# A change to a kernel

A Trainium2 kernel in raw Bass. Each change is traced through the code before it is run; then its result is given, and at the end why.

## The inputs

From the reference program:

~~~python
D_MODEL = 1024
BATCH = 1
SEQ = 512
DEPTH = 1
GRID_W = 64
CTX_LEN = 256
NA_HEADS = 8
NA_HEAD_DIM = 64
NA_WIDTH = NA_HEADS * NA_HEAD_DIM
NA_KH = 8
NA_KW = 16
NA_QB_W = 16
NA_KB_W = NA_QB_W + NA_KW
NA_NCB = GRID_W // NA_QB_W
HG_HEADS = 4
HG_DK = 128
HG_WIDTH = HG_HEADS * HG_DK
HG_CHUNK = 64
MIX_WIDTH = NA_WIDTH + HG_WIDTH
IN_COLS = 3 * NA_WIDTH + 5 * HG_WIDTH
PEER_HEADS = 8
PEER_NKEYS = 128
PEER_EXPERTS = PEER_NKEYS * PEER_NKEYS
PEER_TOPK = 16
PEER_DQ = 256
PEER_BLOCK = 128
N_MOD = 6
EPS = 1e-6
DEPTH_2 = 2
N_MEM = 256
HEAD_DIM = 64
N_MEM_HEADS = 4
MEM_WIDTH = N_MEM_HEADS * HEAD_DIM
CONV_WIDTH = D_MODEL - MEM_WIDTH
CONV_K = 3
N_Q_HEADS = CONV_WIDTH // HEAD_DIM
N_KV_HEADS = 4
GROUP = N_Q_HEADS // N_KV_HEADS
Q_WIDTH = N_Q_HEADS * HEAD_DIM
KV_WIDTH = N_KV_HEADS * HEAD_DIM
A_PROJ = 3 * CONV_WIDTH + MEM_WIDTH
B_PROJ = Q_WIDTH + MEM_WIDTH
WINDOW = 128
BLOCK = 128
REL_BUCKETS = 32
REL_MAX_DIST = 128
N_A = DEPTH_2 // 2
N_B = DEPTH_2 - N_A
def setup_inputs(seed=0):
    out = dict(first_inputs(seed))
    for name, value in second_inputs(seed + 1).items():
        if name != "x":
            out[name + "_2"] = value
    return out
def setup_inputs(seed=0):
    import zlib
    import numpy as np
    out = dict(_drawn_inputs(seed))
    spreads = {}
    factors = {'b_mod': 3.397,
     'norm1': 3.205,
     'na_rpb': 8.0,
     'hg_lb': 3.259,
     'hg_norm': 4.134,
     'kv_norm_2': 6.553,
     'b_sinks_2': 8.0,
     'mem_norm_2': 8.0}
    for name, (base, spread) in spreads.items():
        noise = np.random.default_rng([zlib.crc32(name.encode()), seed]).standard_normal(out[name].shape)
        drawn = base * np.exp(spread * noise) if base else spread * noise
        out[name] = jnp.asarray(drawn.astype(out[name].dtype))
    for name, factor in factors.items():
        out[name] = (out[name] * factor).astype(out[name].dtype)
    return out
~~~

## The kernel

This version passes the check below. Parts that the changes do not touch are left out, as marked.

~~~python
from contextlib import ExitStack
import math
import numpy as np
import concourse.bass as bass
from concourse import mybir
from concourse.alu_op_type import AluOpType as ALU
ACT = mybir.ActivationFunctionType
AX = mybir.AxisListType
F32 = mybir.dt.float32
F32R = mybir.dt.float32r
U32 = mybir.dt.uint32
ds = bass.ds
P = 128
D, T, L, MEM = 1024, 512, 256, 256
KC = D // P
TT, LT = T // P, L // P
# ... lines 17 to 26 left out
PE_H, NKEYS, TOPK = 8, 128, 16
# ... lines 28 to 39 left out
SMALL_AT = [(sum(SMALL_WIDTHS[:n]), w) for n, w in enumerate(SMALL_WIDTHS)]
SMALL = sum(SMALL_WIDTHS)
def bucket_starts():
    half = BUCKETS // 2
# ... lines 44 to 48 left out
class Chain:
    def __init__(self, engine, sem):
        self.engine, self.sem, self.done, self.turn = engine, sem, 0, 0
# ... lines 52 to 56 left out
        self.before, self.per, self.turn, self.done = self.done, per, i * per + self.done, 0
# ... lines 58 to 60 left out
def program(nc, io, out):
# ... lines 62 to 73 left out
    ps = whole.enter_context(nc.psum_tensor("ps", [P, 8, 512], F32))
    const = sb("const", [P, SMALL])
    ident, ones, vA, vB, sinks, pick, eps = [const[:, at:at + n] for at, n in SMALL_AT]
# ... lines 77 to 94 left out
        sp.nop(nofuse=True)
# ... lines 96 to 117 left out
        sp.nop(nofuse=True)
# ... lines 119 to 142 left out
    def product(pe, parts, u, t, bank, hi, lo, n=KC, chunk_in=None):
# ... lines 144 to 222 left out
    with front:
# ... lines 224 to 233 left out
        def three_pass(pe, bank, u, hi, lo, arrived=None):
# ... lines 235 to 244 left out
        with ExitStack() as local:
# ... lines 246 to 271 left out
            scored, logits, exps, probs, turned, pT_ready, weighed, pair_out = (sem("na_scored"), sem("na_logits"), sem("na_exps"), sem("na_probs"),
# ... lines 273 to 310 left out
            with nc.Block() as block:
# ... lines 312 to 349 left out
                def _(pe):
# ... lines 351 to 406 left out
                    def weigh(n):
                        r, b = n // BLOCKS, n % BLOCKS
                        if b == 0:
                            pe.wait_ge(staged, turn_of[r, VT2] + 1)
                            if r:
                                pe.wait_ge(pair_out, r)
                        pe.wait_ge(pT_ready, 2 * n + 2)
                        for t in range(KEYS // P):
                            tile = 2 * b + t if t < 2 else 2 * BLOCKS + t - 2
                            for h in range(2):
                                hp = slice(DH * h, DH * h + DH)
                                mm = pe.matmul(ps[hp, 6, b * P:(b + 1) * P], v[:, r % 2, tile, hp], pT[:, n % 2, h, t * P:(t + 1) * P],
                                               start=t == 0, stop=t == KEYS // P - 1)
                        mm.then_inc(weighed, 1)
# ... lines 421 to 567 left out
                def _(dve):
# ... lines 569 to 604 left out
                    for a in range(2):
                        last = dve.tensor_tensor(mod[:, 0:2 * KC, a], ps[:, 7, 0:4 * M_FIRST].rearrange("p (m a) -> p m a", a=2)[:, :, a],
# ... lines 607 to 609 left out
                    for a in range(2):
                        last = dve.scalar_tensor_tensor(gain1[:, :, a], mod[:, KC:2 * KC, a], 1.0, vA[:, ROWS_A["norm1"]:ROWS_A["norm1"] + KC], ALU.add, ALU.mult)
# ... lines 612 to 632 left out
        with ExitStack() as local:
# ... lines 634 to 645 left out
            key = q_key[:, T:].rearrange("p (d t) -> p d t", d=2)
# ... lines 647 to 664 left out
            args, exps, cuts, leveled, rects = stage_sem("hg_args"), stage_sem("hg_exps"), stage_sem("hg_cuts"), stage_sem("hg_leveled"), stage_sem("hg_rects")
# ... lines 666 to 678 left out
            GROUPS = (range(0, 4), range(4, LEVELS))
# ... lines 680 to 689 left out
            with nc.Block() as block:
# ... lines 691 to 898 left out
                def _(dve):
# ... lines 900 to 922 left out
                    def cut_args(i, d, g):
                        for l in GROUPS[g]:
# ... lines 925 to 930 left out
                            last = dve.tensor_tensor(ok, wide, bk, ALU.subtract)
                        last.then_inc(args, 1)
                    def cut_parts(i, d, g):
                        dve.wait_ge(exps, 8 * i + 4 * d + 3 + g)
                        for l in GROUPS[g]:
# ... lines 936 to 940 left out
                            last = dve.tensor_tensor(x, x, both(q_key, l, q_at, k0 + k_at), ALU.mult)
                        last.then_inc(cuts, 1)
                    def decayed(i, d):
                        dve.wait_ge(exps, 8 * i + 4 * d + 1)
                        dve.tensor_tensor(kd[d], kd[d], key[:, d, :], ALU.mult).then_inc(kd_ready, 1)
                        dve.wait_ge(exps, 8 * i + 4 * d + 2)
# ... lines 947 to 979 left out
                    for i in range(HG_H):
# ... lines 981 to 1015 left out
                        dve.tensor_reduce(block_, masked[:, :, :, :, :].rearrange("p c d l t -> p c t (d l)"), AX.X, ALU.add).then_inc(reduced, 1)
# ... lines 1017 to 1026 left out
    def residual_block(name, n, tiles, pieces, gate, prefetched=SPLIT, again=None):
        per, turns_ = SPLIT, n // SPLIT
        with ExitStack() as local:
            parts = split_buffers(local, name)
            sqr = sb(f"{name}_sqr", [P, 2, T], on=local)
            with nc.Block() as block:
# ... lines 1033 to 1066 left out
                def _(dve):
                    def add(u, i):
                        projected(dve, u, i)
                        x = xT[:, ds(i * per + u, 1), :].rearrange("p a t -> p (a t)")
                        if gate is None:
                            dve.tensor_tensor(x, ps[:, u, :], x, ALU.add).then_inc(evacuated[u], 1)
                        else:
                            dve.scalar_tensor_tensor(x, ps[:, u, :], gate(i * per + u), x, ALU.mult, ALU.add).then_inc(evacuated[u], 1)
# ... lines 1075 to 1088 left out
    class Memory:
        def __init__(self, on):
            self.sq = sb("mem_sq", [P, 4, T], on=on)
            self.r = sb("mem_r", [P, MEM], on=on)
            self.x_in, self.mem_in, self.squared, self.summed, self.rooted = [sem(f"mem_{x}") for x in ("x_in", "in", "squared", "summed", "rooted")]
        def load(self, sp):
            sp.dma_start(xT[:, :, :], io["x"].rearrange("p (k t) -> p k t", t=T)).then_inc(self.x_in, 16)
            sp.dma_start(memT[:, :, :], io["mem"].rearrange("p (k t) -> p k t", t=MEM)).then_inc(self.mem_in, 16)
        def square(self, act):
            act.wait_ge(self.mem_in, 16)
            for g in range(4):
                act.activation(self.sq[:, g, :], memT[:, 2 * g:2 * g + 2, :].rearrange("p k n -> p (k n)"), ACT.Square).then_inc(self.squared, 1)
# ... lines 1101 to 1124 left out
    RING = 14
    HK = PE_H * TOPK
    GROUPS = 4
    PER = P // GROUPS
    ROUND = PER // 8
    ROUNDS, TOKENS = PER // ROUND, GROUPS * ROUND
    PITCH = PER - ROUND
    ring = sb("pe_ring", [P, RING, D], on=local)
    htok = sb("pe_htok", [P, TT, D], on=local)
    spot = sb("pe_spot", [P, 2, GROUPS, (ROUND + 1) * PER - ROUND], on=local)
    idx = sb("pe_idx", [P, TT, HK], U32, on=local)
    idxf = sb("pe_idxf", [P, 2, HK], on=local)
    vidx = sb("pe_vidx", [P, 2, P], U32, on=local)
    g = sb("pe_g", [P, TT, HK], on=local)
    dots = sb("pe_dots", [P, 2, HK], on=local)
    wgt = sb("pe_wgt", [P, 2, HK], on=local)
    PAIR = 2
    soft = sb("pe_soft", [P, PAIR, TOPK], on=local)
    total = sb("pe_total", [P, PAIR], on=local)
    iota16 = sb("pe_iota16", [P, TOPK], on=local)
    HT = T // 2
    work = sb("la_work", [P, 10 * HT], on=local)
# ... lines 1147 to 1153 stand in the diff
        return nc.alloc_sbuf_tensor_at(name, shape, dt, offset=where[holder] + 4 * at)
    qT = within("la_w_hi", "pe_qT", 0, [P, 2, T])
    keysT = within("la_w_hi", "pe_keysT", 2 * T, [P, 2, 2, NKEYS])
    cand = within("la_w_hi", "pe_cand", 3 * T, [P, PAIR, TOPK, TOPK])
    match = within("la_w_hi", "pe_match", 4 * T, [P, 2, PAIR * TOPK, TOPK])
    top, itopf, placef = [within("la_w_hi", f"pe_{x}", 6 * T + n * 64, [P, 2, PAIR, TOPK]) for n, x in enumerate(("top", "itopf", "placef"))]
    itop, place = [within("la_w_hi", f"pe_{x}", 6 * T + n * 64, [P, 2, PAIR, TOPK], U32) for n, x in ((3, "itop"), (4, "place"))]
    picked = within("la_w_hi", "pe_picked", 6 * T + 5 * 64, [P, 2, PAIR * TOPK])
# ... lines 1162 to 1175 left out
    gated = sb("la_gated", [P, 2 + HT], on=local)
# ... lines 1177 to 1183 left out
    land = [sem(f"pe_land{k}") for k in range(RING)]
    keys_in, q_ready, scored, s_ready, h_turned, h_left, mem_left, iota_in = (sem("pe_keys_in"), sem("pe_q_ready"), sem("pe_scored"), sem("pe_s_ready"),
                                                                      sem("pe_h_turned"), sem("pe_h_left"), sem("pe_mem_left"), sem("pe_iota_in"))
    soft_arg, soft_exp, idx_ready, pe_v, vidx_turned, vidx_ready = (sem("pe_soft_arg"), sem("pe_soft_exp"), sem("pe_idx_ready"), sem("pe_chain"),
                                                              sem("pe_vidx_turned"), sem("pe_vidx_ready"))
    dot_done, gelu_done, wgt_done, wgt_turned, spot_ready, v_used = (sem("pe_dot_done"), sem("pe_gelu_done"), sem("pe_wgt_done"), sem("pe_wgt_turned"),
                                                               sem("pe_spot_ready"), sem("pe_v_used"))
    y_out, y_turned, y_added, y_squared, y_summed = sem("pe_y_out"), sem("pe_y_turned"), sem("pe_y_added"), sem("pe_y_squared"), sem("pe_y_summed")
# ... lines 1192 to 1197 left out
    at_first, at_scored, at_logits, at_exps, at_probs, at_turned, at_pT, at_weighed = [sem(f"at_{x}") for x in
                                                                            ("first", "scored", "logits", "exps", "probs", "turned", "pT", "weighed")]
    o_ready, o_stored, la_v, la_a = sem("la_o_ready"), sem("la_o_stored"), sem("la_v_chain"), sem("la_a_chain")
# ... lines 1201 to 1254 stand in the diff
        def rest(self):
            self.until(1e9)
    CT = CONV // P
# ... lines 1258 to 1260 left out
    for at, group in enumerate(FF_GROUPS):
        FF_STEPS += [("in", f) for f in group[at > 0:]]
# ... lines 1263 to 1277 left out
        at = n % PRODUCTS
# ... lines 1279 to 1288 left out
    for at in range(PRODUCTS):
        BANK.append(4 + at % BANKS)
    for at in range(PRODUCTS):
# ... lines 1292 to 1329 left out
    with nc.Block() as block:
        @block.sync
        def _(sp):
            def load_keys(h):
                if h >= 2:
                    sp.wait_ge(scored, h - 1)
                sp.dma_start(keysT[:, h % 2, :, :], io["keys"][h * P:(h + 1) * P, :].rearrange("p (s k) -> p s k", s=2)).then_inc(keys_in, 16)
            load_keys(0)
            sp.dma_start(iota16[:, :], io["const_iota16"]).then_inc(iota_in, 16)
# ... lines 1339 to 1369 left out
            for p in range(2):
# ... lines 1371 to 1374 left out
                for i in range(CT):
                    for c in (i, 2 * CT + i, CT + i):
                        tile(n, io["a_in"], c * P)
# ... lines 1378 to 1381 left out
                for j in range(KC):
                    tile(n, io["a_out"], j * P)
                    n += 1
# ... lines 1385 to 1392 stand in the diff
                    tile(n, io["b_q"] if kind == "q" else io["w_kv"], (i + 2 * (kind == "v")) * P)
                    n += 1
                if p == 0:
                    sp.wait_ge(st_used, AT_KV)
                    sp.nop(nofuse=True)
                    sp.dma_start(biases[0][:, :, :], io["swa_bias"].rearrange("p (h n) -> p h n", h=SWA_H)).then_inc(bias_in, 16)
                for j in range(KC):
                    tile(n, io["b_out"], j * P)
# ... lines 1401 to 1404 left out
            sp.wait_ge(o_stored, 16 * 2 * KC)
        @block.gpsimd
        def _(pool):
# ... lines 1408 to 1414 stand in the diff
                    if j % TOPK == 0:
# ... lines 1416 to 1421 stand in the diff
                    pool.nop(nofuse=True)
                    at = token(j)
                    pool.indirect_dma_start(ring[:, n % RING, :], None, io["v"], bass.IndirectOffsetOnAxis(vidx[:, t % 2, at:at + 1], 0)).then_inc(land[n % RING], 16)
        @block.tensor
        def _(pe):
            def route(h):
# ... lines 1428 to 1438 left out
                for side in range(2):
                    pe.wait_ge(q_ready, 2 * h + side + 1)
                    for t in range(TT):
                        mm = pe.matmul(ps[:, 6 + side, t * P:(t + 1) * P], qT[:, side, t * P:(t + 1) * P], keysT[:, h % 2, side, :], start=True, stop=True)
                mm.then_inc(scored, 1)
            def turn_indices(t):
# ... lines 1445 to 1451 stand in the diff
                if t:
                    pe.wait_ge(spot_ready, ROUNDS * t)
                if t == 2:
                    pe.wait_ge(rooted, 1)
                pe.transpose(ps[:, 3, HT + P:2 * HT], wgt[:, t % 2, :], ident[:, :]).then_inc(wgt_turned, 1)
            def sum_v(t, j):
                if j == 0 and t:
                    pe.wait_ge(y_out, t)
                if j % TOKENS == 0:
                    pe.wait_ge(spot_ready, ROUNDS * t + j // TOKENS + 1)
                n, at = TURN["v", t, j], token(j)
                pe.wait_ge(land[n % RING], 16 * (n // RING + 1))
                grp, i = at // PER, at % PER
                lo = PER * (i % ROUND) + PITCH - ROUND * (i // ROUND)
                for half in range(2):
                    mm = pe.matmul(ps[PER * grp:PER * grp + PER, half, :], spot[:, j // TOKENS % 2, grp, lo:lo + PER],
# ... lines 1468 to 1486 stand in the diff
                mm.then_inc(y_summed, 1)
            def sums_beside():
# ... lines 1489 to 1511 stand in the diff
                    pe.wait_ge(st_free[BANK[n]], FREED[n])
            def part(n, i, k, hi, lo, first, last):
# ... lines 1514 to 1523 left out
            def opening(n, hi, lo, beside, arrived, order=None, chunks=range(KC), held=None):
# ... lines 1525 to 1534 left out
                for u in range(BANKS):
                    if u in begun:
                        part(n + u, order[-1], chunks[order[-1]], hi, lo, False, True).then_inc(st_used, 1)
# ... lines 1538 to 1545 left out
            def all_free(n, banks):
                for bank in banks:
                    if bank in BANK[:n]:
                        pe.wait_ge(st_free[bank], BANK[:n].count(bank))
# ... lines 1550 to 1607 left out
            def attend(p, block_, n, beside):
                steps = attention(p, block_, n)
# ... lines 1610 to 1653 left out
            def half(p, beside):
                n = p * PRODUCTS
                if p:
                    pe.wait_ge(y_added, 2 * TT)
# ... lines 1658 to 1660 left out
                steps = attention(p, 0, n)
# ... lines 1662 to 1676 left out
                steps, first = attention(p, 1, n), True
# ... lines 1678 to 1713 left out
            pe.wait_ge(h_left, TT)
            for n in range(len(mem_tiles)):
                u, bank = n % 4, ps[:, n // 2, n % 2 * MEM:(n % 2 + 1) * MEM]
# ... lines 1717 to 1728 left out
            turn_indices(0)
            for t in range(2):
                turn_weights(t)
                for j in range(P):
# ... lines 1733 to 1747 stand in the diff
        @block.scalar
        def _(act):
            link = Chain(act, la_a)
            def route(h):
# ... lines 1752 to 1757 left out
                for side in range(2):
                    for t in range(TT):
                        last = act.activation(s_of[t][:, h, side, :], ps[:, 6 + side, t * P:(t + 1) * P], ACT.Copy)
                last.then_inc(s_ready, 1)
            def exps(t, u):
# ... lines 1763 to 1773 stand in the diff
                    act.wait_ge(v_used, t * P + (r - 1) * TOKENS)
                if r == ROUNDS - 1 and t < 2:
                    act.wait_ge(vidx_ready, t + 2)
                act.activation(spot[:, r % 2, :, PITCH:PITCH + (PER + 1) * (ROUND - 1) + 1:PER + 1],
                               ps[:, 3, HT + P:2 * HT].rearrange("p (g i) -> p g i", g=GROUPS)[:, :, r * ROUND:(r + 1) * ROUND], ACT.Copy).then_inc(spot_ready, 1)
            def leave(t):
                act.wait_ge(v_used, (t + 1) * P)
                if t:
                    act.wait_ge(y_summed, t)
# ... lines 1783 to 1810 stand in the diff
                    return
                act.wait_ge(st_landed[n % RAW], 16 * (n // RAW + 1))
                if n >= SPLIT:
                    act.wait_ge(st_used, n - SPLIT + 1)
                else:
                    routed(act, TT - 1, PE_H - 1)
                nk = chunks_of(n)
                act.activation(parts_hi[:, n % SPLIT, 0:nk, :], raw(n, nk), ACT.Copy).then_inc(st_hi, 1)
            def root(p, norm):
                cols = slice(p * HT, (p + 1) * HT)
                bank, e = (ps[:, 3, 0:HT], 0) if norm < 0 else (ps[:, 7, 0:HT], 1)
                if norm < 0:
                    act.wait_ge(y_summed, 2 * p + 2)
# ... lines 1824 to 1828 left out
                act.activation(rstd[:, cols], rstd[:, cols], ACT.Exp, scale=-0.5).then_inc(rooted, 1)
# ... lines 1830 to 1872 left out
            def attend(p, block_, beside):
                steps = attention(p, block_)
# ... lines 1875 to 1910 left out
            def half(p, beside):
# ... lines 1912 to 1924 left out
                steps = attention(p, 0)
# ... lines 1926 to 1951 left out
                steps = attention(p, 1)
                act.wait_ge(st_used, n)
                for i, (kind, _) in enumerate(QKV[p]):
# ... lines 1955 to 1962 left out
                    if p and i >= BANKS:
                        if i == BANKS + 4:
                            act.wait_ge(st_used, n - 1 - i + QKV[p].index(("v", 1)) + 1)
# ... lines 1966 to 1976 left out
            for t in range(TT):
                act.wait_ge(h_turned, t + 1)
                act.activation(htok[:, t, :], ps[:, 2 * (t % 2):2 * (t % 2) + 2, :].rearrange("p b n -> p (b n)"), ACT.Copy).then_inc(h_left, 1)
# ... lines 1980 to 1982 left out
            for u in range(2, len(UNITS[0])):
                for h in UNITS[0][u]:
                    route(h)
                exps(0, u)
# ... lines 1987 to 1990 left out
            gelu(0)
            place_weights(0, 0)
# ... lines 1993 to 2020 stand in the diff
            exps(3, 2)
# ... lines 2022 to 2028 stand in the diff
        @block.vector
        def _(dve):
# ... lines 2031 to 2070 left out
            def experts(t, u, heads):
                n = len(heads)
                cols = slice(heads[0] * TOPK, (heads[-1] + 1) * TOPK)
# ... lines 2074 to 2076 left out
                for side in range(2):
                    last = dve.tensor_tensor(match[:, side, 0:n * TOPK, :], placef[:, side, 0:n, :].rearrange("p t k -> p (t k)").unsqueeze(2).broadcast_to([P, n * TOPK, TOPK]),
                                             iota16[:, :].unsqueeze(1).broadcast_to([P, n * TOPK, TOPK]), ALU.is_equal)
                link(last)
                for side in range(2):
                    m4 = match[:, side, 0:n * TOPK, :].rearrange("p (t k) a -> p t k a", t=n)
                    last = dve.tensor_tensor(m4, m4, itopf[:, side, 0:n, :].unsqueeze(2).broadcast_to([P, n, TOPK, TOPK]), ALU.mult)
                link(last)
# ... lines 2085 to 2094 stand in the diff
                link(dve.tensor_tensor(g[:, t, cols].rearrange("p (t k) -> p t k", t=n), soft[:, 0:n, :], total[:, 0:n].unsqueeze(2).broadcast_to([P, n, TOPK]), ALU.mult))
            def choose(t, u):
                best_keys(t, UNITS[t][u])
                best_pairs(len(UNITS[t][u]))
                experts(t, u, UNITS[t][u])
            def dot(t, j):
                n = TURN["u", t, j]
                dve.wait_ge(land[n % RING], 16 * (n // RING + 1))
                dve.tensor_tensor_reduce(ring[:, n % RING, :], ring[:, n % RING, :], htok[:, t, :], 1.0, 0.0, ALU.mult, ALU.add, dots[:, t % 2, j:j + 1]).then_inc(dot_done, 1)
            def token_indices(t):
                dve.wait_ge(vidx_turned, t + 1)
# ... lines 2106 to 2114 stand in the diff
                    kk = half * (KC // 2) + k
                    x = xT[:, kk, t * P:(t + 1) * P]
# ... lines 2117 to 2139 stand in the diff
                    return
                nk = chunks_of(n)
                dve.wait_ge(st_hi, n + 1)
# ... lines 2143 to 2154 left out
            def add_x(p, n, k):
                dve.wait_ge(st_used, n + 1)
                x = xT[:, k, p * HT:(p + 1) * HT]
                dve.tensor_tensor(x, slot(n), x, ALU.add).then_inc(freed(n), 1)
            def attention(p, block_):
                units, base = units_of(p, block_), unit_base(p, block_)
                s_att, out_bank, bias = s_atts[p], out_banks[p], biases[p]
                def logits(u):
# ... lines 2163 to 2167 left out
                    bank = score_bank(p, u).rearrange("p (b n) -> p b n", b=2)
# ... lines 2169 to 2202 left out
            def attend(p, block_, beside):
                steps = attention(p, block_)
# ... lines 2205 to 2251 left out
                        chunk_lo(p, 1 + 2 * block_, j - 1, gain_at)
                chunk_lo(p, 1 + 2 * block_, KC - 1, gain_at)
            def half(p, beside):
                n = p * PRODUCTS
                r = rstd[:, p * HT:(p + 1) * HT]
                if p == 0:
# ... lines 2258 to 2269 stand in the diff
                    beside()
                    scaled(p, n, q_of(pr), DH ** -0.5)
                    split_lo(n + SPLIT)
# ... lines 2273 to 2276 left out
                steps = attention(p, 0)
# ... lines 2278 to 2315 left out
                steps = attention(p, 1)
# ... lines 2317 to 2345 left out
            choose(0, 0)
            dve.wait_ge(h_left, TT)
            for u, heads in enumerate(UNITS[0]):
                if u + 1 < len(UNITS[0]):
# ... lines 2350 to 2397 stand in the diff
def constants():
    c = {}
    s, t = np.arange(P)[:, None] % 32, np.arange(32)[None, :]
    pairs = np.zeros((P, 2, LEVELS - 1, 32), np.float32)
    for n in range(2, LEVELS):
        half = CH >> (n + 1)
# ... lines 2404 to 2414 left out
def tiled(w, n=P):
    rows, cols = w.shape
# ... lines 2417 to 2421 left out
    at = []
# ... lines 2423 to 2428 left out
    at = np.asarray(at).reshape(3, NA_H // 2, 2, P, NA_KH * 2 * NA_KW).transpose(1, 3, 2, 0, 4)
# ... lines 2430 to 2436 left out
    at = np.stack([np.where(inside, bucket * SWA_H + h, rel.size) for h in range(SWA_H)], 1)
# ... lines 2438 to 2466 left out
def kernel(**inputs):
# ... lines 2468 to 2470 left out
    arrays, io = {}, {}
    for name, a in layout(inputs).items():
        arrays[f"in_{name}"] = a
        io[name] = nc.dram_tensor(f"in_{name}", a.shape, mybir.dt.from_np(a.dtype), kind="ExternalInput").ap()
# ... lines 2475 to 2478 left out
~~~

## The check

Each version is built for the chip and then run in the instruction-level simulator with its race detector on. The run must end, and the outputs must be finite and agree with the reference within bounds. A version can fail by a data race, a semaphore race, a deadlock, NaN or inf, wrong values, a read of memory that it has not written, or a refusal by the build. The simulator fills memory that was never written with NaN and refuses most reads of bytes that still belong to an earlier tile.

## Change 1, to the kernel above

~~~diff
--- before.py
+++ after.py
@@ -1147,7 +1147,7 @@
     flat = lambda x: x.rearrange("p a n -> p (a n)")
     s_of = [x.rearrange("p (h s n) -> p h s n", h=PE_H, s=2) for x in
             (work[:, 0:2 * D], flat(yT[:, 0:4, :]), flat(yT[:, 4:8, :]), wring[:, 4 * D:6 * D])]
-    ytok = htok[:, 0, :]
+    ytok, y_part = htok[:, 0, :], [htok[:, 2, :], htok[:, 3, :]]
     RAW, BANKS = 5, 3
     parts_hi = sb("la_w_hi", [P, SPLIT, KC, P], F32R, on=local)
     def within(holder, name, at, shape, dt=F32):
@@ -1201,54 +1201,76 @@
     mem_tiles = [(layer * 4 + side * 2 + pair) * P for side in range(2) for layer in range(2) for pair in range(2)]
     UNITS = [[[0], [1], [2, 3], [4, 5], [6, 7]]] + [[[0, 1], [2, 3], [4, 5], [6, 7]]] * (TT - 1)
     COUNTED = [sum(len(u) for u in UNITS[:t]) for t in range(TT + 1)]
-    FIRST_V, AHEAD, STEP, LAG = 12, 14, 3, 5
-    EARLY = (P - FIRST_V) // 2
-    TURN_AT, SUM_AT, SQUARES_AT = 84, (16, 32), 60
+    UNIT_U = 2 * TOPK
+    GROUPS_U, GROUP_U, GROUP_V = 7, 8, 10
+    EARLY, HEAD = GROUPS_U * GROUP_U, 12
+    AHEAD, STEP, LAG = 14, 3, 5
+    TURN_AT, SUM_AT, SQUARES_AT = (108, 84), (16, 32), 60
     def gathers():
+        v_next = P - 4 * (UNIT_U // 2 + 12)
         for j in range(P):
             yield "u", 0, j
+        for j in range(v_next):
+            yield "v", 0, j
         for j in range(P):
-            yield "v", 0, j
-            if j >= FIRST_V:
-                yield "u", 1, j - FIRST_V
-        for j in range(P - FIRST_V, P):
             yield "u", 1, j
-        for j in range(P):
+            if j % 2:
+                yield "v", 0, v_next
+                v_next += 1
+            if j % UNIT_U == UNIT_U - 1:
+                for k in range(v_next, v_next + 12):
+                    yield "v", 0, k
+                v_next += 12
+        v_next = P - GROUPS_U * (GROUP_U + GROUP_V)
+        for j in range(v_next):
             yield "v", 1, j
-            if j >= FIRST_V and j % 2:
-                yield "u", 2, (j - FIRST_V) // 2
+        for j in range(EARLY):
+            yield "u", 2, j
+            yield "v", 1, v_next
+            v_next += 1
+            if j % GROUP_U == GROUP_U - 1:
+                for k in range(v_next, v_next + GROUP_V):
+                    yield "v", 1, k
+                v_next += GROUP_V
         for j in range(EARLY, P):
             yield "u", 2, j
         for j in range(AHEAD):
             yield "u", 3, j
-        for j in range(P):
-            yield "v", 2, j
-            if j + AHEAD < P:
-                yield "u", 3, j + AHEAD
-        for j in range(P):
-            yield "v", 3, j
+        v_next = 0
+        for k in range(AHEAD, 2 * P):
+            while v_next < P and 8 * v_next <= 5 * (k - AHEAD):
+                yield "v", 2, v_next
+                v_next += 1
+            if k < P:
+                yield "u", 3, k
+            else:
+                yield "w", 3, k - P
     ORDER = list(gathers())
     TURN = {gather: n for n, gather in enumerate(ORDER)}
+    assert len(TURN) == 2 * TT * P
     def used_at(kind, t, j):
-        return TURN[kind, t, j] - TURN["u", 2, EARLY] + LAG
+        return TURN[kind, t, j] - TURN["u", 2, EARLY + HEAD] + LAG
     DOTTED = [used_at("u", t, HK - 1) for t in range(TT)]
-    def sum_at(t, j):
-        return used_at("v", t, j) + (2 * STEP if t == 3 else 0)
-    SUMMED = sum_at(3, P - 1)
-    LAST = SUMMED + 6 * STEP
+    HALF_DOTTED = used_at("u", 3, HK // 2 - 1)
+    SUMMED = [used_at("v", 2, P - 1), used_at("w", 3, P - 1)]
+    LAST = SUMMED[1] + 5 * STEP
     def token(j):
         return PER * (j % GROUPS) + j // GROUPS
     def sum_bank(t, half):
-        return 0 if (t, half) == (TT - 1, 1) else 2
+        return 0 if t >= 2 and half else 2
     def routed(eng, t, h):
         eng.wait_ge(idx_ready, COUNTED[t] + [h in u for u in UNITS[t]].index(True) + 1)
     class Beside:
-        def __init__(self, steps=iter(())):
-            self.steps, self.tick = steps, 0
-            self.next = next(steps, None)
+        def __init__(self, *lines):
+            self.tick, self.lines = 0, [[next(steps), steps] for steps in lines]
         def until(self, at):
-            while self.next is not None and self.next <= at:
-                self.next = next(self.steps, None)
+            while self.lines:
+                line = min(self.lines, key=lambda x: x[0])
+                if line[0] > at:
+                    return
+                line[0] = next(line[1], None)
+                if line[0] is None:
+                    self.lines.remove(line)
         def __call__(self, share=1):
             self.tick += share
             self.until(self.tick * LAST / TICKS)
@@ -1385,8 +1407,8 @@
                 ff_tiles(n, 0)
                 n += N_FF
                 if p:
-                    sp.wait_ge(v_used, TT * P)
-                    sp.wait_ge(dot_done, TT * HK)
+                    sp.wait_ge(v_used, (TT - 1) * P)
+                    sp.wait_ge(dot_done, (TT + 1) * HK)
                     sp.nop(nofuse=True)
                     sp.dma_start(biases[1], io["swa_bias"].rearrange("p (h n) -> p h n", h=SWA_H)).then_inc(bias_in, 16)
                 for kind, i in QKV[p]:
@@ -1408,7 +1430,10 @@
             def slot_free(n):
                 if n >= RING:
                     kind, t, j = ORDER[n - RING]
-                    pool.wait_ge(dot_done if kind == "u" else v_used, t * P + j + 1)
+                    if kind == "v":
+                        pool.wait_ge(v_used, t * P + j + 1)
+                    else:
+                        pool.wait_ge(dot_done, (t + (kind == "w")) * HK + j + 1)
             for n, (kind, t, j) in enumerate(gathers()):
                 slot_free(n)
                 if kind == "u":
@@ -1416,6 +1441,9 @@
                         routed(pool, t, j // TOPK)
                     pool.nop(nofuse=True)
                     pool.indirect_dma_start(ring[:, n % RING, :], None, io["u"], bass.IndirectOffsetOnAxis(idx[:, t, j:j + 1], 0)).then_inc(land[n % RING], 16)
+                elif kind == "w":
+                    pool.nop(nofuse=True)
+                    pool.indirect_dma_start(ring[:, n % RING, :], None, io["v"], bass.IndirectOffsetOnAxis(idx[:, t, j:j + 1], 0)).then_inc(land[n % RING], 16)
                 else:
                     if j == 0:
                         pool.wait_ge(vidx_ready, t + 1)
@@ -1445,7 +1473,7 @@
                 routed(pe, t, PE_H - 1)
                 if t:
                     pe.wait_ge(vidx_ready, t)
-                    pe.wait_ge(spot_ready, ROUNDS * min(t, 2) - (t < 3))
+                    pe.wait_ge(spot_ready, ROUNDS * t - 1)
                 pe.transpose(ps[:, 3, HT:HT + P], idxf[:, t % 2, :], ident[:, :]).then_inc(vidx_turned, 1)
             def turn_weights(t):
                 pe.wait_ge(wgt_done, t + 1)
@@ -1468,19 +1496,26 @@
                                    ring[:, n % RING, half * 512:(half + 1) * 512], start=i == 0, stop=i == PER - 1)
                 mm.then_inc(v_used, 1)
             def turn_sum(t, half):
-                pe.wait_ge(y_out, t + 1)
                 bank = sum_bank(t, half)
-                if bank == 2 and (t or half):
-                    pe.wait_ge(y_added, 2 * t + half)
+                if t < 3:
+                    pe.wait_ge(y_out, t + 1)
+                else:
+                    pe.wait_ge(dot_done, (TT + 1) * HK)
+                if t or half:
+                    pe.wait_ge(y_added, 2 * t + (half if t < 2 else 0))
                 for k in range(KC // 2):
                     at = (half * (KC // 2) + k) * P
-                    mm = pe.transpose(ps[:, bank, k * P:(k + 1) * P], ytok[:, at:at + P], ident[:, :])
+                    if t < 3:
+                        mm = pe.transpose(ps[:, bank, k * P:(k + 1) * P], ytok[:, at:at + P], ident[:, :])
+                    else:
+                        pe.matmul(ps[:, bank, k * P:(k + 1) * P], y_part[0][:, at:at + P], ident[:, :], start=True, stop=False)
+                        mm = pe.matmul(ps[:, bank, k * P:(k + 1) * P], y_part[1][:, at:at + P], ident[:, :], start=False, stop=True)
                 mm.then_inc(y_turned, 1)
             def add_squares(t):
                 pe.wait_ge(y_squared, t + 1)
                 if t == 1:
-                    pe.wait_ge(vidx_ready, TT)
-                if t % 2 == 0:
+                    pe.wait_ge(vidx_ready, TT - 1)
+                if t == 0:
                     pe.wait_ge(spot_ready, ROUNDS * (t + 1) + SQUARES_AT // TOKENS + 2)
                 for k in range(KC):
                     mm = pe.matmul(ps[:, 3, t % 2 * P:(t % 2 + 1) * P], ones[:, :], ytok[:, k * P:(k + 1) * P], start=k == 0, stop=k == KC - 1)
@@ -1489,23 +1524,15 @@
                 yield DOTTED[2] + 3 * STEP
                 turn_weights(2)
                 for j in range(P):
-                    if sum_at(2, j) > DOTTED[3] + 3 * STEP >= sum_at(2, j - 1):
-                        yield DOTTED[3] + 3 * STEP
-                        turn_weights(3)
-                    yield sum_at(2, j)
+                    yield used_at("v", 2, j)
                     sum_v(2, j)
-                for j in range(P):
-                    yield sum_at(3, j)
-                    sum_v(3, j)
-                    if j in SUM_AT:
-                        turn_sum(2, SUM_AT.index(j))
-                    if j == SQUARES_AT:
-                        add_squares(2)
-                yield SUMMED + 2 * STEP
-                turn_sum(3, 0)
-                turn_sum(3, 1)
-                yield SUMMED + 5 * STEP
-                add_squares(3)
+            def turns_beside():
+                for t in (2, 3):
+                    yield SUMMED[t - 2] + (2 if t == 2 else 1) * STEP
+                    for half in range(2):
+                        turn_sum(t, half)
+                    yield SUMMED[t - 2] + (5 if t == 2 else 4) * STEP
+                    add_squares(t)
             def taken(n):
                 pe.wait_ge(st_lo, n + 1)
                 if FREED[n]:
@@ -1733,15 +1760,14 @@
                     sum_v(t, j)
                     if t and j in SUM_AT:
                         turn_sum(0, SUM_AT.index(j))
-                    if j == TURN_AT:
+                    if j == TURN_AT[t]:
                         turn_indices(t + 1)
                     if t and j == SQUARES_AT:
                         add_squares(0)
-            turn_indices(3)
             turn_sum(1, 0)
             turn_sum(1, 1)
             add_squares(1)
-            beside = Beside(sums_beside())
+            beside = Beside(sums_beside(), turns_beside())
             half(0, beside)
             beside.rest()
             half(1, Beside())
@@ -1763,11 +1789,11 @@
                 act.wait_ge(soft_arg, COUNTED[t] + u + 1)
                 n = len(UNITS[t][u])
                 act.activation(soft[:, 0:n, :], soft[:, 0:n, :], ACT.Exp).then_inc(soft_exp, 1)
-            def gelu(t):
-                act.wait_ge(dot_done, (t + 1) * HK)
+            def gelu(t, part=slice(0, HK)):
+                act.wait_ge(dot_done, t * HK + part.stop)
                 if t >= 2:
                     act.wait_ge(wgt_turned, t - 1)
-                act.activation(wgt[:, t % 2, :], dots[:, t % 2, :], ACT.Gelu).then_inc(gelu_done, 1)
+                act.activation(wgt[:, t % 2, part], dots[:, t % 2, part], ACT.Gelu).then_inc(gelu_done, 1)
             def place_weights(t, r):
                 act.wait_ge(wgt_turned, t + 1)
                 if ROUNDS * t + r >= 2:
@@ -1783,28 +1809,25 @@
                 act.activation(ytok, ps[:, 0:2, :].rearrange("p b n -> p (b n)"), ACT.Copy).then_inc(y_out, 1)
             def square(t):
                 act.wait_ge(y_added, 2 * t + 2)
+                if t == 3:
+                    act.wait_ge(y_summed, t)
                 act.activation(ytok.rearrange("p (k n) -> p k n", k=KC), xT[:, :, t * P:(t + 1) * P], ACT.Square).then_inc(y_squared, 1)
-            def weights_beside():
+            def gelus_beside():
                 yield DOTTED[2] + STEP
                 gelu(2)
+                yield HALF_DOTTED + STEP
+                gelu(3, slice(0, HK // 2))
+                yield DOTTED[3] + STEP
+                gelu(3, slice(HK // 2, HK))
+            def weights_beside():
                 for r in range(ROUNDS):
-                    yield sum_at(2, (r - 1) * TOKENS) + STEP if r >= 2 else DOTTED[2] + 4 * STEP
+                    yield used_at("v", 2, (r - 1) * TOKENS) + STEP if r >= 2 else DOTTED[2] + 4 * STEP
                     place_weights(2, r)
-                yield DOTTED[3] + STEP
-                gelu(3)
-                yield DOTTED[3] + 4 * STEP
-                place_weights(3, 0)
-                yield sum_at(2, P - 1) + STEP
+                yield SUMMED[0] + STEP
                 leave(2)
-                for r in range(1, ROUNDS):
-                    if r >= 2:
-                        yield sum_at(3, (r - 1) * TOKENS) + STEP
-                    place_weights(3, r)
-                    if r == 3:
-                        square(2)
-                yield SUMMED + STEP
-                leave(3)
-                yield SUMMED + 4 * STEP
+                yield SUMMED[0] + 4 * STEP
+                square(2)
+                yield SUMMED[1] + 3 * STEP
                 square(3)
             def split_hi(n):
                 if n >= 2 * PRODUCTS:
@@ -1993,28 +2016,28 @@
             place_weights(0, 1)
             exps(1, 0)
             place_weights(0, 2)
+            place_weights(0, 3)
             exps(1, 1)
-            place_weights(0, 3)
+            place_weights(0, 4)
             exps(1, 2)
-            place_weights(0, 4)
             place_weights(0, 5)
+            place_weights(0, 6)
             exps(1, 3)
-            place_weights(0, 6)
             place_weights(0, 7)
+            gelu(1)
             exps(2, 0)
-            gelu(1)
             place_weights(1, 0)
             leave(0)
             place_weights(1, 1)
+            exps(2, 1)
             place_weights(1, 2)
-            exps(2, 1)
+            exps(2, 2)
             place_weights(1, 3)
-            exps(2, 2)
+            exps(2, 3)
             place_weights(1, 4)
             square(0)
-            exps(2, 3)
+            exps(3, 0)
             place_weights(1, 5)
-            exps(3, 0)
             place_weights(1, 6)
             exps(3, 1)
             place_weights(1, 7)
@@ -2022,7 +2045,7 @@
             exps(3, 3)
             leave(1)
             square(1)
-            beside = Beside(weights_beside())
+            beside = Beside(gelus_beside(), weights_beside())
             half(0, beside)
             beside.rest()
             half(1, Beside())
@@ -2085,10 +2108,13 @@
                 for side in range(2):
                     last = dve.tensor_reduce(picked[:, side, 0:n * TOPK], match[:, side, 0:n * TOPK, :], AX.X, ALU.add)
                 link(last)
-                dve.scalar_tensor_tensor(idx[:, t, cols], picked[:, 0, 0:n * TOPK], float(NKEYS), picked[:, 1, 0:n * TOPK], ALU.mult, ALU.add)
-                if t >= 2:
-                    dve.wait_ge(vidx_turned, t - 1)
-                dve.scalar_tensor_tensor(idxf[:, t % 2, cols], picked[:, 0, 0:n * TOPK], float(NKEYS), picked[:, 1, 0:n * TOPK], ALU.mult, ALU.add).then_inc(idx_ready, 1)
+                experts_in = dve.scalar_tensor_tensor(idx[:, t, cols], picked[:, 0, 0:n * TOPK], float(NKEYS), picked[:, 1, 0:n * TOPK], ALU.mult, ALU.add)
+                if t == 2:
+                    dve.wait_ge(vidx_turned, 1)
+                if t == 3:
+                    experts_in.then_inc(idx_ready, 1)
+                else:
+                    dve.scalar_tensor_tensor(idxf[:, t % 2, cols], picked[:, 0, 0:n * TOPK], float(NKEYS), picked[:, 1, 0:n * TOPK], ALU.mult, ALU.add).then_inc(idx_ready, 1)
                 dve.wait_ge(soft_exp, COUNTED[t] + u + 1)
                 link(dve.tensor_reduce(total[:, 0:n], soft[:, 0:n, :], AX.X, ALU.add))
                 link(dve.reciprocal(total[:, 0:n], total[:, 0:n]))
@@ -2106,9 +2132,20 @@
                 if t >= 2:
                     dve.wait_ge(v_used, (t - 1) * P)
                 dve.tensor_copy(vidx[:, t % 2, :], ps[:, 3, HT:HT + P]).then_inc(vidx_ready, 1)
-            def weigh(t):
-                dve.wait_ge(gelu_done, t + 1)
-                dve.tensor_tensor(wgt[:, t % 2, :], wgt[:, t % 2, :], g[:, t, :], ALU.mult).then_inc(wgt_done, 1)
+            def weigh(t, part=slice(0, HK)):
+                after = t + (part.start > 0) + 1
+                dve.wait_ge(gelu_done, after)
+                dve.tensor_tensor(wgt[:, t % 2, part], wgt[:, t % 2, part], g[:, t, part], ALU.mult).then_inc(wgt_done, 1)
+            def add_row(j):
+                n, y, w = TURN["w", 3, j], y_part[j % 2], wgt[:, 1, j:j + 1]
+                dve.wait_ge(land[n % RING], 16 * (n // RING + 1))
+                if j % (HK // 2) == 0:
+                    dve.wait_ge(wgt_done, TT + j // (HK // 2))
+                if j < 2:
+                    dve.tensor_scalar(y, ring[:, n % RING, :], w, None, ALU.mult).then_inc(dot_done, 1)
+                else:
+                    dve.wait_ge(dot_done, TT * HK + j - 1)
+                    dve.scalar_tensor_tensor(y, ring[:, n % RING, :], w, y, ALU.mult, ALU.add).then_inc(dot_done, 1)
             def add_sum(t, half):
                 dve.wait_ge(y_turned, 2 * t + half + 1)
                 for k in range(KC // 2):
@@ -2117,23 +2154,27 @@
                     last = dve.scalar_tensor_tensor(x, ps[:, sum_bank(t, half), k * P:(k + 1) * P], mod[:, 5 * KC + kk, 0:1], x, ALU.mult, ALU.add)
                 last.then_inc(y_added, 1)
             def dots_beside():
-                for j in range(EARLY, HK):
+                for j in range(EARLY + HEAD, HK):
                     yield used_at("u", 2, j)
                     dot(2, j)
                 for j in range(HK):
-                    if used_at("u", 3, j) > DOTTED[2] + 2 * STEP >= used_at("u", 3, j - 1) if j else False:
-                        yield DOTTED[2] + 2 * STEP
-                        weigh(2)
                     yield used_at("u", 3, j)
                     dot(3, j)
+                for j in range(HK):
+                    yield used_at("w", 3, j)
+                    add_row(j)
+            def weights_beside():
+                yield DOTTED[2] + 2 * STEP
+                weigh(2)
+                yield HALF_DOTTED + 2 * STEP
+                weigh(3, slice(0, HK // 2))
                 yield DOTTED[3] + 2 * STEP
-                weigh(3)
-                for half in range(2):
-                    yield sum_at(3, SUM_AT[half]) + STEP
-                    add_sum(2, half)
-                yield SUMMED + 3 * STEP
-                add_sum(3, 0)
-                add_sum(3, 1)
+                weigh(3, slice(HK // 2, HK))
+            def sums_beside():
+                for t in (2, 3):
+                    yield SUMMED[t - 2] + (3 if t == 2 else 2) * STEP
+                    for half in range(2):
+                        add_sum(t, half)
             late = Chain(dve, la_v)
             def split_lo(n):
                 if n >= 2 * PRODUCTS:
@@ -2258,12 +2299,20 @@
                     for u in range(SPLIT):
                         split_lo(u)
                     dve.memset(gated[:, 0:2], 0.0)
+                    add_sum(1, 0)
+                    for j in range(EARLY, EARLY + 3):
+                        dot(2, j)
+                    add_sum(1, 1)
+                    for j in range(EARLY + 3, EARLY + 8):
+                        dot(2, j)
                 dve.wait_ge(rooted, p * (NORMS + 1) + 1)
                 for k in range(KC):
                     x = xT[:, k, p * HT:(p + 1) * HT]
                     dve.scalar_tensor_tensor(x, x, vA[:, ROWS_A["norm_f"] + k:ROWS_A["norm_f"] + k + 1], r, ALU.mult, ALU.mult).then_inc(x_scaled, 1)
                     if k:
                         chunk_lo(p, 0, k - 1, ROWS_B["norm_mix"])
+                    if p == 0 and k % 2:
+                        dot(2, EARLY + 8 + k // 2)
                 chunk_lo(p, 0, KC - 1, ROWS_B["norm_mix"])
                 dve.wait_ge(rooted, p * (NORMS + 1) + 2)
                 for pr in range(PAIRS):
@@ -2350,48 +2399,27 @@
                     choose(0, u + 1)
                 for j in range(heads[0] * TOPK, (heads[-1] + 1) * TOPK):
                     dot(0, j)
-                    if j == TURN_AT + 16:
+                    if j == P - UNIT_U // 2:
                         token_indices(0)
             weigh(0)
             choose(1, 0)
             for j in range(HK):
                 dot(1, j)
-                if j == 8:
-                    choose(1, 1)
-                if j == 32:
-                    choose(1, 2)
-                if j == 56:
-                    choose(1, 3)
-                if j == 84:
+                if j % UNIT_U == UNIT_U - 1 and j + 1 < HK:
+                    choose(1, (j + 1) // UNIT_U)
+                if j == 116:
                     token_indices(1)
-                if j == 96:
-                    choose(2, 0)
             weigh(1)
-            for j in range(EARLY):
-                dot(2, j)
-                if j == 4:
-                    choose(2, 1)
-                if j == 8:
-                    add_sum(0, 0)
-                if j == 12:
-                    choose(2, 2)
-                    add_sum(0, 1)
-                if j == 20:
-                    choose(2, 3)
-                if j == 28:
-                    choose(3, 0)
-                if j == 36:
-                    choose(3, 1)
-                if j == 40:
+            choose(2, 0)
+            for group in range(GROUPS_U):
+                if group in (1, 2):
+                    add_sum(0, group - 1)
+                if group == 5:
                     token_indices(2)
-                if j == 44:
-                    choose(3, 2)
-                if j == 50:
-                    choose(3, 3)
-            token_indices(3)
-            add_sum(1, 0)
-            add_sum(1, 1)
-            beside = Beside(dots_beside())
+                for j in range(group * GROUP_U, (group + 1) * GROUP_U):
+                    dot(2, j)
+                choose(2 + (group >= 3), (group + 1) % 4)
+            beside = Beside(dots_beside(), weights_beside(), sums_beside())
             half(0, beside)
             beside.rest()
             half(1, Beside())
~~~

### Trace

1. Hunks in order.
 - `y_part` aliases `htok[:, 2]` and `htok[:, 3]`.
 - Gather order, `used_at`, `SUMMED`, `sum_bank` and `Beside` are rewritten. Kind `"w"` is V rows of token tile 3, gathered by token.
 - SP's wait before `biases[1]` becomes v_used 384 and dot_done 640.
 - Pool: `slot_free` and the `"w"` gather into `ring`.
 - PE: `turn_indices` wait, `turn_sum` (banks 2 and 0), `add_squares` (bank 3), `sums_beside`/`turns_beside`, `TURN_AT`.
 - ACT: half `gelu`, `square`, two beside lines, order of `exps`/`place_weights`.
 - DVE: `experts` for t=3, `weigh` halves, `add_row`, 12 dots inside `half(0)`, new main order.

2. Gather counts. v0: 128-4·28=16 first, 64 interleaved, 48 in blocks, total 128. v1: 2 first, then 7·18=126. For v2 the last needs 8·127=1016 <= 5(k-14), so k=218, inside the loop to 255. u3 is 14+114, w is 128. Total 1024, so `assert len(TURN) == 2 * TT * P` holds.

3. Ring reuse. `slot_free` for a w predecessor waits `(t + (kind == "w")) * HK + j + 1` = 512+j+1. dot_done counts 512 dots, then rows, all on DVE in that order. The first row brings 513. Each `land` wait remains 16·(n//14+1), and the next fill of a slot waits for its consumer. No other increment can meet these waits.

4. First phase: can ACT, PE and DVE block one another? `choose(1, 1)` follows dot 31 and needs `exps(1, 1)`, behind `place_weights(0, 3)`, which needs v_used 32. By u1 31 the v0 gathers are 16+16=32, the last right after u1 31. The pool's wait for head 2 stands at u1 32, after 12 more v0 rows. So v0 31 lands.
 `choose(1, 2)` needs v_used 48 with 60 issued; `choose(1, 3)` needs 80 with 88 issued.
 `token_indices(1)` stands after dot 116 and needs `turn_indices(1)` after sum 108. v0 108 is issued beside u1 113. Sum 108 is round 6 and needs spot_ready 7, the same as the wait `ROUNDS * t - 1`. `place_weights(0, 7)` waits vidx_ready 2, so it reads bank 3 only after DVE has copied the indices. This closes.

5. Second phase. DVE group 1 starts with `add_sum(0, 0)`, needing sum 16 of t=1; v1 0..19 are issued before u2 8. Group 2 needs sum 32; v1 reaches 37 before u2 16. `turn_sum(0, 1)` needs y_added 1, already given in group 1.
 `choose(3, 0)` ends group 3. `exps(3, 0)` is behind `place_weights(1, 4)` (v_used 176, v1 47 issued before u2 24) and `square(0)` (y_added 2). It closes.
 `choose(3, 1)` ends group 4 and needs `place_weights(1, 6)`, v_used 208. v1 79 is issued next to u2 37, and sum 79 needs spot_ready 13. Good.
 Group 5 opens with `token_indices(2)`: sum 84 needs spot_ready 14, and `turn_indices(2)` needs 15, both given by then; v1 84 is issued before u2 40. `place_weights(1, 7)` then needs vidx_ready 3 and v_used 224; v1 95 comes with u2 43, before `choose(3, 2)`. No cycle.

6. Bank 3. `add_squares(0)` after sum 60 waits spot_ready 13; `place_weights(1, 5)` needs v_used 192, whose sums PE issues later. TensorE finishes matmuls in program order, as the Trainium skill's TensorE page states. `add_squares(1)` waits vidx_ready 3, now the last index copy, since `turn_indices(3)` is gone. For t=2 the spot wait vanishes: is ACT still reading bank 3? All eight placements precede v_used 384, then `leave(2)`, y_out, y_added 6, y_squared 3. `turn_weights(2)` still waits rooted 1. Closed; for t=3 no placement exists.

7. `half(0)`. Dots 56..58, 59..63 and k=1,3,5,7 giving 64..67 are exactly HEAD=12; `dots_beside` starts at 68. `add_sum(1, 0)` needs `leave(1)`, whose v1 rows are all issued before u2 56. The norm reads xT only after rooted 1, which follows both sums.

8. Weights. `gelu(2)` gives 3, the halves of tile 3 give 4 and 5. `weigh` waits `t + (part.start > 0) + 1`: 4 and 5. `add_row(0)` waits wgt_done 4, `add_row(64)` waits 5. In DVE's order `weigh(3, first)` is at HALF_DOTTED+6; w 0 comes after 64 further u3 turns. The second is at DOTTED[3]+6, row 64 at least 64 turns after w 0. So neither wait precedes its own producer. `gelu(3)` overwrites `wgt[:, 1]` after wgt_turned 2.

9. Row sums. Row 2 waits dot_done 513, so row 0 is complete; row j waits 512+j-1, so row j-2 is. Rows 0 and 1 initialise the two buffers by `tensor_scalar`, so nothing unwritten is read. Each partition is a token of tile 3, `idx[:, 3, j]` selects its V row and `wgt[:, 1, j:j + 1]` its fp32 scalar. Operands are SBUF on DVE; the sum is the right one.
 Does row 0 or 1 overwrite a tile a dot still reads? Row 0 writes `htok[:, 2]`; wgt_done 4 implies 448 dots complete, hence all of tile 2. Row 1 writes `htok[:, 3]`, read by dot(3, 127) earlier on the same DVE queue. No `dot_done` wait in `add_row(1)` covers that pair; row 2 would be covered by 513. It is a write after a read on one strict FIFO engine. The Trainium skill's VectorE page says the next op does not start until the pipe empties, though it warns that a read after write is not made safe and that an unheld op can start earlier. Read-then-write keeps the elements' order here, but the detector's treatment is not printed. A small residue remains.

10. Token sums in PSUM. `sum_bank(2, 1)` and `sum_bank(3, 1)` are bank 0. `turn_sum(2)` waits y_out 3, after ACT has read banks 0 and 1, and y_added 4 frees bank 2. `turn_sum(3)` waits y_added 6 and dot_done 640. Its two matmuls per k have `start=True` then `start=False` adjacently. The next k's `start` clears the bits of the whole bank, as the Trainium skill's PSUM page says, but the earlier group is finished and its data stay. Each product is `y_part.T @ ident`, so the pair gives the transposed total.
 `ytok`: `square(3)` waits y_summed 3, so PE has read tile 2's squares.

11. Beside timing. DOTTED[2]=59+5=64; `turn_weights(2)` at 73, first placement at 76, first sum at 74+5=79. Tile 2 after SUMMED[0]: leave +3, turn +6, add +9, square +12, squares +15. Tile 3: turn +3, add +6, square +9, squares +12, with LAST at +15. The order of producers and consumers holds. An empty `Beside()` has no lines, and `until` returns.

12. t=3 `experts`: idx_ready rides on the idx write, the last read of `picked`, so `split_hi` may reuse that memory. Buffers used later (`soft`, `total`, `g`) have their own allocations. `biases[1]`'s address is left out; its dot_done 640 alone does not order turn_sum(3)'s reads of `y_part`, but the load stands after half 1's feed-forward tiles, and PE opens half 1 with y_added 8.

13. Every count, bank and order traced closes. The riskiest access is `add_row(1)` over `htok[:, 3]`; next is the long choice interleaving, closed by the issued v rows of steps 4 and 5. The forecast is a pass, with some doubt for the omitted placements.

Verdict before the run: it passes the check (chance of passing: 77 in 100).

### Result

The version deadlocked.

~~~text
DeadlockException: Deadlock detected!
simulate(): machine quiescent with 26 timeline(s) still parked — deadlock:
  core 0 I-13177: parked on SemWait { wait: SyncWait { sync_type: semaphore, id: 235, ant_name: Some("pe_y_added"), wait_mode: sem_ge_imm, wait_value: Some(3), wait_reg: None }, receive_overhead_ns: 29 }
  core 0 I-24240: parked on SemWait { wait: SyncWait { sync_type: semaphore, id: 235, ant_name: Some("pe_y_added"), wait_mode: sem_ge_imm, wait_value: Some(4), wait_reg: None }, receive_overhead_ns: 8 }
  core 0 I-28461: parked on SemWait { wait: SyncWait { sync_type: semaphore, id: 243, ant_name: Some("st_hi"), wait_mode: sem_ge_imm, wait_value: Some(1), wait_reg: None }, receive_overhead_ns: 7 }
[cut]
~~~

## Trying a fix

The three printed waits form a circle; the message is cut before the other 23. `pe_y_added` 3 is PE's wait in `turn_sum(1, 1)`, 2·1+1. `pe_y_added` 4 is ACT's in `square(1)`, 2·1+2. `st_hi` 1 is DVE's in `split_lo(0)`. The count stands at 2 until `add_sum(1, 0)`, which the change moved from before `half(0, beside)` to behind `split_lo` inside it. `split_hi(0)` likely stands in ACT's `half(0)`, and ACT reaches that only after `square(1)`. So DVE waits for ACT and ACT for sums behind DVE's wait. Both sums of tile 1 have to precede the first `split_lo`. Moving that loop behind them keeps the new dots between and after the sums; moving `square(1)` would delay what `rooted` needs. No other printed sum stands so.

~~~diff
--- before.py
+++ after.py
@@ -2297,6 +2297,4 @@
                 r = rstd[:, p * HT:(p + 1) * HT]
                 if p == 0:
-                    for u in range(SPLIT):
-                        split_lo(u)
                     dve.memset(gated[:, 0:2], 0.0)
                     add_sum(1, 0)
@@ -2306,4 +2304,6 @@
                     for j in range(EARLY + 3, EARLY + 8):
                         dot(2, j)
+                    for u in range(SPLIT):
+                        split_lo(u)
                 dve.wait_ge(rooted, p * (NORMS + 1) + 1)
                 for k in range(KC):
~~~

`add_sum(1, 0)` needs `turn_sum(1, 0)`, which asks only for y_out 2 and y_added 2; `add_sum(1, 1)` then brings y_added to 4 and frees `square(1)`. The eight dots need u2 rows whose ring slots wait for v1 sums that precede both turns. No count changes. The risk is a second fault not yet reached: in the later part of `half(0)`, the row sums over `htok`, or, in half 1, the left-out address of `biases[1]`. Chance of passing: 77 in 100.

The patched version passed the check.

The run confirms the cycle and that nothing behind it fails the check; it was not run on a chip. The patch cures the fault; both hunks form one move. The order that it takes back, `split_lo` ahead of the sums, could never run with ACT's order; the five dots after `add_sum(1, 1)` need not precede the loop. "ring slots wait for v1 sums" is false for two dots: u2 56 and 58 wait for dots 54 and 55. The place of `split_hi(0)` was guessed, since the lines of ACT's `half` that would call it are left out; the next section shows from printed lines that it comes after `square(1)`.

## Why change 1 failed

The rule comes from the code: each queue halts at its own wait. ACT's `split_hi` for these tiles waits `routed(act, TT - 1, PE_H - 1)`, which DVE meets only after `exps(3, 2)`, and the printed ACT lines from there to `square(1)` hold no `split_hi`. Before the change both sums preceded `half(0, beside)`. A chip would hang too (not run), since no queue in the circle can pass its wait.

The trace in hindsight. Step 7 went wrong. It took up `add_sum(1, 0)` in `half(0)` and closed it with "needs `leave(1)`, whose v1 rows are all issued before u2 56". That checks the producers of the sum but not what DVE meets before reaching it: the two context lines `for u in range(SPLIT):` and `split_lo(u)` just above the insertion.

Step 7 also says that `rooted` 1 "follows both sums" without asking whether the sums are reached. Following `dve.wait_ge(st_hi, n + 1)` to ACT's `split_hi`, and then reading ACT's tail `leave(1)`, `square(1)`, `half(0, beside)`, would have shown it.

Steps 4 and 5 searched for cycles but stopped before this point; their issue counts hold when recounted. Step 13's "Every count, bank and order traced closes" is therefore false. The residue in step 9 over `htok[:, 3]` is in lines that the patch leaves alone, and the patched version passed, which does not settle the chip.

To carry over. When a change moves a call that increments a semaphore later on its engine, list every wait that it now stands behind, those inside called functions included, and check that no producer of those waits stands, on its own queue or through another, behind a wait for the moved increment.
